# A change to a kernel

A Trainium2 kernel in Tile. Each change is traced through the code before it is run; then its result is given, and at the end why.

## The inputs

From the reference program:

~~~python
D_MODEL = 1024
BATCH = 1
SEQ = 1024
DEPTH = 1
CHUNK = 64
EPS = 1e-6
SSM_WIDTH = 512
SSM_GROUP = 16
SSM_GROUPS = SSM_WIDTH // SSM_GROUP
SSM_STATE = 64
DT_MIN = 1e-3
DT_MAX = 1e-1
ATT_HEADS = 8
HEAD_DIM = 128
ATT_WIDTH = ATT_HEADS * HEAD_DIM
Q_BLOCK = 128
N_BRANCHES = 2
IN_SPLITS = (
    SSM_WIDTH,
    SSM_WIDTH + ATT_WIDTH,
    SSM_WIDTH + 2 * ATT_WIDTH,
    SSM_WIDTH + 3 * ATT_WIDTH,
    SSM_WIDTH + 3 * ATT_WIDTH + ATT_HEADS,
    SSM_WIDTH + 3 * ATT_WIDTH + ATT_HEADS + D_MODEL,
)
IN_COLS = SSM_WIDTH + 3 * ATT_WIDTH + ATT_HEADS + N_BRANCHES * D_MODEL
PEER_HEADS = 8
PEER_KEYS = 128
PEER_EXPERTS = PEER_KEYS * PEER_KEYS
PEER_QUERY = 256
PEER_HALF = PEER_QUERY // 2
PEER_TOPK = 16
TOKEN_BLOCK = 128
kernel_name = "hybrid_s5_fox_peer_block"
~~~

The reference program's inputs, by name, type and shape:

~~~text
x: float32 [1, 1024, 1024]
mix_norm_g: float32 [1, 1024]
w_in: float32 [1, 1024, 5640]
ssm_a_re: float32 [1, 32, 64]
ssm_a_im: float32 [1, 32, 64]
ssm_log_step: float32 [1, 32]
ssm_b_re: float32 [1, 32, 64, 16]
ssm_b_im: float32 [1, 32, 64, 16]
ssm_c_re: float32 [1, 32, 16, 64]
ssm_c_im: float32 [1, 32, 16, 64]
ssm_d: float32 [1, 512]
ssm_w_glu: float32 [1, 512, 2048]
fox_forget_bias: float32 [1, 8]
q_norm_g: float32 [1, 128]
k_norm_g: float32 [1, 128]
w_out: float32 [1, 1024, 1024]
ffn_norm_g: float32 [1, 1024]
peer_w_query: float32 [1, 1024, 2048]
peer_sub_keys: float32 [1, 8, 2, 128, 128]
peer_u: float32 [1, 16384, 1024]
peer_v: float32 [1, 16384, 1024]
~~~

## The kernel

This version passes the check below. Parts that the changes do not touch are left out, as marked.

~~~python
import math
from contextlib import ExitStack
import concourse.bass as bass
import concourse.tile as tile
from concourse import mybir
from concourse._compat import with_exitstack
import concourse._compat as _compat
def _warn_once_fixed(msg, *args, **kwargs):
    kwargs.pop("level", None)
    pass
_compat.warn_once_per_call_stack = _warn_once_fixed
_compat.log.warn_once_per_call_stack = _warn_once_fixed
try:
    import concourse.bass as _b
    _b.log.warn_once_per_call_stack = _warn_once_fixed
except Exception:
    pass
FT = mybir.dt.float32
FR = mybir.dt.float32r
BF = mybir.dt.bfloat16
I32 = mybir.dt.int32
U32 = mybir.dt.uint32
AF = mybir.ActivationFunctionType
OP = mybir.AluOpType
AX = mybir.AxisListType.X
S = 1024
D = 1024
P = 128
GROUPS = ((0, 512), (512, 512))
HALF = 1
DENSE = (1, 2, 3, 4, 5)
GATHERED = (0, 6, 7)
H = 8
L = 8
CH = 16
EPS = 1e-6
BESIDE = {"first": (0, 0), "att": (6, 2), "resp": (6, 2), "branch": (7, 3), "glu": (2, 2),
          "out": (5, 3), "norm": (3, 1), "mix": (3, 0)}
SETUP, SCAN = 2, 3
PUMP_ACT, PUMP_ROW = 2.5, 4.7
BATCH = 32
NCAND = 60
PASSES = ((0, 0), (0, 1), (1, 0))
def passes(n, late=0):
    first = [z for z in PASSES if not z[late]]
    return [(k, *z) for k in range(n) for z in first] + [(k, *z) for k in range(n) for z in PASSES if z[late]]
@with_exitstack
def kernel_body(ctx: ExitStack, tc: tile.TileContext, x, w_in, w_f, w_query, w_out, w_glu,
# ... lines 49 to 51 left out
    const = ctx.enter_context(tc.tile_pool(name="const", bufs=1))
    dram = ctx.enter_context(tc.tile_pool(name="dram", bufs=1, space=bass.MemoryType.DRAM))
    psum = ctx.enter_context(tc.tile_pool(name="psum", bufs=1, space=bass.MemoryType.PSUM))
    def mm_bank(shape, dtype=FT):
        return psum.tile(shape, dtype, name="mm", bufs=2)
    def tp_bank(shape, dtype=FT):
        return psum.tile(shape, dtype, name="tp", bufs=2)
    idf = const.tile([P, P], FT)
    idb = const.tile([P, P], BF)
    later = const.tile([P, P], BF)
    with tc.tile_pool(name="setup", bufs=1) as sp:
        jp = sp.tile([P, P], I32)
# ... lines 64 to 67 left out
    none = const.tile([4, P], BF)
    nc.vector.memset(none, 0.0)
    iota = const.tile([P, P], FT)
    nc.gpsimd.iota(iota, pattern=[[1, P]], base=0, channel_multiplier=0,
                   allow_small_or_imprecise_dtypes=True)
    iotb = const.tile([P, 16], BF)
    nc.vector.tensor_copy(iotb, iota[:, :16])
    def row_bcast(pool, name, src, n, parts=P):
        t = pool.tile([parts, n], FT, name=name)
        nc.sync.dma_start(t, bass.AP(tensor=src.tensor, offset=src.offset, ap=[[0, parts], [1, n]]))
        return t
    qg = const.tile([P, 1], FT)
    kg = const.tile([P, 1], FT)
    fb = const.tile([H, 1], FT)
    def load_constants():
        for t, src in ((qg, q_g), (kg, k_g), (fb, f_bias)):
            nc.sync.dma_start(t, src)
        nc.vector.tensor_scalar(qg, qg, float(P) ** -0.5, None, op0=OP.mult)
    cum_end = const.tile([H, 1], FT)
    nc.vector.memset(cum_end, 0.0)
    s_carry = const.tile([P, 2, 16], FT)
    nc.vector.memset(s_carry, 0.0)
    d_u = dram.tile([S, 512], FT, name="d_u")
    d_ck = dram.tile([H, 4, S], FT, name="d_ck")
    d_cq = dram.tile([H, 4, S], FT, name="d_cq")
    d_k = [dram.tile([P, 2, S], FT, name=f"d_k{h}") for h in range(H)]
    d_v = [dram.tile([P, S // P, 2, P], FT, name=f"d_v{h}") for h in range(H)]
    d_m = [dram.tile([P, H, n], FT, name=f"d_m{g}") for g, (_, n) in enumerate(GROUPS)]
    d_sm = dram.tile([P, 32, 256], FT, name="d_sm")
    d_t = [dram.tile([P, H, n], FT, name=f"d_t{g}") for g, (_, n) in enumerate(GROUPS)]
    d_s2 = dram.tile([P, 4, 8, P], FT, name="d_s2")
    d_uT = [dram.tile([P, 16, 2, n // L], FT, name=f"d_uT{g}") for g, (_, n) in enumerate(GROUPS)]
    d_X = [dram.tile([P, 2, n // L, 16], FT, name=f"d_X{g}") for g, (_, n) in enumerate(GROUPS)]
    d_sw = dram.tile([P, 16, 2, P], FT, name="d_sw")
    d_sc = [dram.tile([2, P, 16, P], FT, name=f"d_sc{n}") for n in range(2)]
    d_bb = dram.tile([2, P, 16, CH], FT, name="d_bb")
    d_x = [dram.tile([P, D], FT, name=f"d_x{b}") for b in range(S // P)]
    d_h = [dram.tile([P, D], FT, name=f"d_h{b}") for b in range(S // P)]
    N1 = DENSE[0] * P
    N2 = N1 + P
    d_hT = dram.tile([P, 8, 2, GROUPS[0][1] - N2], FT, name="d_hT")
    d_s = [dram.tile([P, 2, H, 2, 16], FT, name=f"d_s{b}") for b in range(S // P)]
    def rsqrt(pool, out_, m):
        t = pool.tile(list(m.shape), FT, name="rsq_t", bufs=2)
        nc.vector.tensor_scalar(out_.bitcast(I32), m.bitcast(I32), -0.5, 1597463007.0,
                                op0=OP.mult, op1=OP.add)
        for _ in range(3):
            nc.vector.scalar_tensor_tensor(t, out_, -0.5, out_, op0=OP.mult, op1=OP.mult)
            nc.vector.tensor_mul(t, t, m)
            nc.vector.scalar_tensor_tensor(out_, t, 1.5, out_, op0=OP.add, op1=OP.mult)
    def top16(v, best, at):
        for k in range(0, 16, 8):
            nc.vector.max(best[:, k:k + 8], v)
            nc.vector.max_index(at[:, k:k + 8], best[:, k:k + 8], v)
            if k == 0:
                nc.vector.match_replace(v, best[:, 0:8], v, -3.0e38)
    def transposed(dst, src):
        for half in range(2):
            pt = tp_bank([P, 4, P])
            for i in range(4):
                c = half * 4 + i
                nc.tensor.transpose(pt[:, i, :], src[:, c * P:(c + 1) * P], idf)
            hi = dst[:, half * 4:half * 4 + 4, 0, :]
            nc.scalar.activation(hi, pt, AF.Copy)
            nc.vector.tensor_sub(dst[:, half * 4:half * 4 + 4, 1, :], pt, hi)
    def stacked(dst, src, halves=slice(0, 2), groups=slice(0, 16)):
        for j, gh in enumerate(range(2)[halves]):
            for i in range(2):
                nc.sync.dma_start(dst[i * 64:(i + 1) * 64, j], src[i, gh * 64:(gh + 1) * 64, groups])
    def s5_setup():
        G2 = 16
        with tc.tile_pool(name="s5set", bufs=1, side="right") as sp:
            def load(name, src, shape):
                t = sp.tile(shape, FT, name=name)
                nc.sync.dma_start(t, src)
                return t
# ... lines 144 to 150 left out
            def small(name):
                return sp.tile([P, G2], FT, name=name)
            def ts(o, i, a, b=None, op0=OP.mult, op1=OP.add):
                if b is None:
                    nc.vector.tensor_scalar(o, i, a, None, op0=op0)
                else:
                    nc.vector.tensor_scalar(o, i, a, b, op0=op0, op1=op1)
            def stt(o, a, s, b, op0, op1):
                nc.vector.scalar_tensor_tensor(o, a, s, b, op0=op0, op1=op1)
            MAGIC = 12582912.0
            en, er, eq = small("en"), small("er"), small("eq")
            ei = sp.tile([P, G2], I32, name="ei")
# ... lines 163 to 218 left out
            lp = sp.tile([P, 2, 9, G2], FT, name="lp")
# ... lines 220 to 260 left out
            bbr, bbi = sp.tile(big, FT, name="bbr"), sp.tile(big, FT, name="bbi")
            tb = sp.tile(big, FT, name="tb")
# ... lines 263 to 270 left out
            def lam(part, lo, n):
                v = lp[:, part, lo:lo + n, :].rearrange("p n g -> p g n")
                return v[:, :, :, None].to_broadcast([P, G2, n, CH])
            def over(v, n):
                return v[:, :, None, :].to_broadcast([P, G2, n, CH])
            cor = sp.tile([P, G2, 9, CH], FT, name="cor")
            coi = sp.tile([P, G2, 9, CH], FT, name="coi")
            tc9 = sp.tile([P, G2, 9, CH], FT, name="tc9")
# ... lines 279 to 290 left out
            win = sp.tile([P, 2, G2, 8, CH], FT, name="win")
# ... lines 292 to 300 left out
            nc.vector.tensor_add(w1, w1, t8)
            yield
            for g0 in range(0, G2, 2):
                pt = tp_bank([P, 2, 2, P])
                for g in range(2):
                    for i in range(2):
                        nc.tensor.transpose(pt[:, g, i, :],
                                            win[:, i, g0 + g].rearrange("p n c -> p (n c)"), idf)
                wt = sp.tile([P, 2, 2, P], FT, name="wt", bufs=2)
                nc.scalar.activation(wt, pt, AF.Copy)
                nc.sync.dma_start(d_sw[:, g0:g0 + 2], wt)
                yield
            bb = sp.tile([P, 2, G2, CH], FT, name="bb")
            stacked(bb, d_bb)
            rep = sp.tile([P, 2, G2, 8, CH], FT, name="win")
            for gh in range(2):
                nc.vector.tensor_copy(rep[:, gh], over(bb[:, gh], 8))
            for g0 in range(0, 32, 4):
                gh, gg = divmod(g0, 16)
                co = sp.tile([P, 1, 4, P], FT, name="co", bufs=2)
                stacked(co, d_sc[0], slice(gh, gh + 1), slice(gg, gg + 4))
                pk = mm_bank([P, 4, P])
                for j in range(4):
                    nc.tensor.matmul(pk[:, j, :], rep[:, gh, gg + j].rearrange("p n c -> p (n c)"),
                                     co[:, 0, j, :], start=True, stop=True)
                kz = sp.tile([P, 4, 256], FT, name="kz", bufs=2)
                nc.vector.memset(kz[:, :, :P], 0.0)
                nc.scalar.activation(kz[:, :, P:], pk, AF.Copy)
                nc.sync.dma_start(d_sm[:, g0:g0 + 4], kz)
                yield
            o = d_sm[:, :, :]
            for j in range(32):
                nc.sync.dma_start(
                    d_s2[:, j // 8, j % 8, :].rearrange("(t h) m -> t h m", h=CH),
                    bass.AP(tensor=o.tensor, offset=o.offset + j * 256 + P,
                            ap=[[32 * 256 * CH - CH, 8], [32 * 256, CH], [1, P]]))
    lam_re = const.tile([P, 8, 2, 16], FT)
    lam_im = const.tile([P, 8, 2, 16], FT)
    pending, gating = [], []
    apart, apart_ctx = [], ExitStack()
    left = [0.0, 0.0]
    def pump(n, m=0):
        for i, (work, k) in enumerate(((pending, n), (gating, m))):
            left[i] += k
            while left[i] >= 1 and work:
                left[i] -= 1
                if next(work[0], True):
                    work.pop(0)
            if not work:
                left[i] = 0.0
    def front(g):
        t0, GT = GROUPS[g]
        NB, NC, B0 = GT // P, GT // L, t0 // P
        last_group = g + 1 == len(GROUPS)
        def hl_tile():
            return fe.tile([P, 8, 2, GT], FR, name="hT")
        def inverse_root(pool, o, m):
            nc.vector.tensor_scalar(m, m, 1.0 / D, EPS, op0=OP.mult, op1=OP.add)
            rsqrt(pool, o, m)
        def unit(src, part, kk=8):
            pump(*BESIDE[part])
            if g == 0 and part == "att":
                for _ in range(SETUP):
                    next(setup, None)
            parts = []
            for k0 in range(0, kk, 4):
                raw = fe.tile([P, 4, 256], FT, name="wraw", bufs=2)
                nc.sync.dma_start(raw, src[:, k0:k0 + 4, :])
                ws = fe.tile([P, 4, 2, 256], FR, name="ws", bufs=4)
                nc.scalar.activation(ws[:, :, 0, :], raw, AF.Copy)
                nc.vector.tensor_sub(ws[:, :, 1, :], raw, ws[:, :, 0, :])
                parts.append(ws)
            return parts
        def by_token(o, act, w, b, late=1):
            for n, (k, i, j) in enumerate(passes(8, late)):
                nc.tensor.matmul(o, act[:, k, i, b * P:(b + 1) * P], w[k // 4][:, k % 4, j, :],
                                 start=(n == 0), stop=(n == 23))
        def by_column(o, act, w, c, kk=8):
            for n, (k, i, j) in enumerate(passes(kk)):
                nc.tensor.matmul(o, w[k // 4][:, k % 4, i, c * P:(c + 1) * P], act[:, k, j, :],
                                 start=(n == 0), stop=(n == 3 * kk - 1))
        hT = hl_tile()
        with tc.tile_pool(name=f"nrm{g}", bufs=1, side="right", reuse_waits="tile") as sp:
            xs = []
            ms = sp.tile([P, NB], FT, name="ms")
            rs = sp.tile([P, NB], FT, name="rs")
            for b in range(NB):
                xb = sp.tile([P, D], FT, name="xb", bufs=NB)
                nc.sync.dma_start(xb, x[t0 + b * P:t0 + (b + 1) * P, :])
                sq = sp.tile([P, D], FT, name="sq", bufs=NB)
                nc.scalar.activation(sq, xb, AF.Square, accum_out=ms[:, b:b + 1])
                xs.append(xb)
            gmix = row_bcast(sp, "gmix", g_mix, D)
            if g == 0:
                load_constants()
            for b in range(NB):
                inverse_root(sp, rs[:, b:b + 1], ms[:, b:b + 1])
                hb = sp.tile([P, D], FT, name="sq", bufs=NB)
                nc.vector.scalar_tensor_tensor(hb, xs[b], rs[:, b:b + 1], gmix, op0=OP.mult, op1=OP.mult)
                transposed(hT[:, :, :, b * P:(b + 1) * P], hb)
        yield
        with tc.tile_pool(name=f"fg{g}", bufs=1, side="left", reuse_waits="tile") as sp:
            wf = sp.tile([P, 8, H], FT, name="wf")
            nc.sync.dma_start(wf, w_f)
            wfs = sp.tile([P, 8, 2, H], FR, name="wfs")
# ... lines 406 to 409 left out
            for k in range(8):
                for i, j in PASSES:
                    nc.tensor.matmul(pf, wfs[:, k, i, :], hT[:, k, j, :], start=(n == 0), stop=(n == 23))
                    n += 1
            lg = sp.tile([H, GT], FT, name="lg")
            nc.vector.tensor_scalar(lg, pf, fb, None, op0=OP.add)
            ab = sp.tile([H, GT], FT, name="ab")
# ... lines 417 to 420 left out
            ones = sp.tile([H, GT], FT, name="ones")
            nc.vector.memset(ones, 1.0)
            cum = sp.tile([H, GT], FT, name="cum")
            nc.vector.tensor_tensor_scan(cum, ones, lg, cum_end, op0=OP.mult, op1=OP.add)
            nc.vector.tensor_copy(cum_end, cum[:, GT - 1:GT])
            rows = sp.tile([H, 5, GT], FR, name="rows")
# ... lines 427 to 435 left out
        with tc.tile_pool(name=f"upr{g}", bufs=1, side="right", reuse_waits="tile") as sp:
            for c in range(2):
                w = unit(w_in[c], "first")
                for b in range(NB):
                    pp = mm_bank([P, 256])
                    by_token(pp, hT, w, b)
                    ut = sp.tile([P, 256], FT, name="ut", bufs=2)
                    nc.scalar.activation(ut, pp, AF.Copy)
                    nc.sync.dma_start(d_u[t0 + b * P:t0 + (b + 1) * P, c * 256:(c + 1) * 256], ut)
        HC = 2 * NC
        def load_chunks(pool):
            uc = pool.tile([HC, L, 256], FT, name="uc")
            for e in range(2):
                nc.sync.dma_start(uc[e * NC:(e + 1) * NC], d_u[t0:t0 + GT, e * 256:(e + 1) * 256]
                                  .rearrange("(c t) n -> c t n", t=L))
            return uc
        def scan():
            with tc.tile_pool(name=f"scan{g}", bufs=1, side="right", reuse_waits="tile") as ip:
                uc = load_chunks(ip)
                up = ip.tile([HC, 16, L, CH], FT, name="up")
                uT = ip.tile([P, 16, 2, NC], FT, name="uT")
                swt = []
                for k0 in range(0, 16, 8):
                    sw = ip.tile([P, 8, 2, P], FT, name="sw", bufs=2)
                    nc.sync.dma_start(sw, d_sw[:, k0:k0 + 8])
                    swt.append(sw)
                X = ip.tile([P, 2, NC + 1, 16], FT, name="X")
                nc.vector.tensor_copy(up, uc.rearrange("c t (q h) -> c q t h", q=16))
                for q0 in range(0, 16, 4):
                    pt = tp_bank([P, 4, 2, NC])
                    for q in range(4):
                        nc.tensor.transpose(pt[:, q].rearrange("p e c -> p (e c)"),
                                            up[:, q0 + q].rearrange("c t h -> c (t h)"), idf[:HC, :HC])
                    nc.scalar.activation(uT[:, q0:q0 + 4], pt, AF.Copy)
                nc.sync.dma_start(d_uT[g], uT)
                nc.vector.tensor_copy(X[:, :, 0], s_carry)
                for g0 in range(0, 16, 2):
                    pt = psum.tile([P, 2, 2, NC], FT, name="S", bufs=2)
                    for gg in range(2):
                        e, k = divmod(g0 + gg, 8)
                        for gh in range(2):
                            for i in range(2):
                                nc.tensor.matmul(pt[gh * 64:gh * 64 + 64, gg, i, :],
                                                 swt[e][:, k, i, gh * 64:gh * 64 + 64],
                                                 uT[:, 2 * k + gh, e, :], start=True, stop=True)
                    nc.scalar.activation(X[:, :, 1:, g0:g0 + 2].rearrange("p i c g -> p g i c"), pt, AF.Copy)
                shape = [P, 8, 2, 16]
                def advance(to, re, im, state, swapped):
                    t1 = ip.tile(shape, FT, name="t1", bufs=2)
                    t2 = ip.tile(shape, FT, name="t2", bufs=2)
                    nc.vector.tensor_mul(t1, re, state)
                    nc.vector.tensor_mul(t2, im, swapped)
                    nc.vector.tensor_add(to, to, t1)
                    nc.vector.tensor_add(to, to, t2)
# ... lines 490 to 504 left out
        sp = ap_ctx.enter_context(tc.tile_pool(name=f"att{g}", bufs=1, side="left", reuse_waits="tile"))
        pj = apart[0] if g else sp
        for hp in range(4):
# ... lines 508 to 512 left out
            ss = pj.tile([P, 2, NB, 2], FT, name="ss", bufs=2)
            rs = pj.tile([P, 2, NB, 2], FT, name="rs", bufs=2)
            for qk in range(2):
                w = unit(w_in[2 + 4 * qk + hp], "att")
                raw = pj.tile([P, NB, 2, P], FT, name="qkraw", bufs=2)
                for b in range(NB):
# ... lines 519 to 521 left out
                    for h in range(2):
                        sq = pj.tile([P, P], FT, name="sq")
                        nc.scalar.activation(sq, raw[:, b, h], AF.Square, accum_out=ss[:, qk, b, h:h + 1])
                raws.append(raw)
            nc.vector.tensor_scalar(ss, ss, 1.0 / P, EPS, op0=OP.mult, op1=OP.add)
            rsqrt(pj, rs, ss)
            qkT = []
            for qk, gv in ((0, qg), (1, kg)):
# ... lines 530 to 533 left out
                xT = sp.tile([P, 2, 2, GT], FR, name=("qT", "kT")[qk])
                for h in range(2):
                    pt = tp_bank([P, NB, P])
                    for b in range(NB):
                        nc.tensor.transpose(pt[:, b, :], raw[:, b, h, :], idf)
                    pt = pt.rearrange("p a b -> p (a b)")
                    nc.scalar.activation(xT[:, h, 0, :], pt, AF.Identity, scale=gv)
                    nc.vector.scalar_tensor_tensor(xT[:, h, 1, :], pt, gv, xT[:, h, 0, :],
                                                   op0=OP.mult, op1=OP.subtract)
                qkT.append(xT)
            qT, kT = qkT
            w = unit(w_in[10 + hp], "att")
            vs = sp.tile([P, 2, NB, 2, P], FR, name="vs")
            for b in range(NB):
# ... lines 548 to 550 left out
                nc.vector.tensor_sub(vs[:, :, b, 1, :], pp, vs[:, :, b, 0, :])
            if not last_group:
                for h in range(2):
                    nc.sync.dma_start(d_k[2 * hp + h][:, :, t0:t0 + GT], kT[:, h].bitcast(FT))
                    nc.sync.dma_start(d_v[2 * hp + h][:, B0:B0 + NB], vs[:, h].bitcast(FT))
            wg = unit(w_in[18 + hp], "att")
            for h in range(2):
                hd = 2 * hp + h
                n_keys = t0 + GT
                rk = sp.tile([4, S], FR, name="rk")
                nc.gpsimd.dma_start(rk[:, :n_keys], d_ck[hd, :, :n_keys])
                rq = sp.tile([4, GT], FR, name="rq")
                nc.gpsimd.dma_start(rq, d_cq[hd, :, t0:t0 + GT])
                keys = [(kT[:, h], t0)]
                if g:
                    kp = sp.tile([P, 2, t0], FR, name="kp")
                    nc.gpsimd.dma_start(kp, d_k[hd][:, :, :t0])
                    vp = sp.tile([P, B0, 2, P], FR, name="vp")
# ... lines 569 to 571 left out
                for b in range(NB):
                    ps = psum.tile([P, S], FT, name="S", bufs=2)
                    qs = slice(b * P, (b + 1) * P)
                    for kt, k0 in keys:
# ... lines 576 to 578 left out
                        for z, (i, j) in enumerate(PASSES):
                            nc.tensor.matmul(o, qT[:, h, i, qs], kt[:, j, :n], start=(z == 0), stop=False)
                        if last:
                            nc.tensor.matmul(o[:, n - P:n], idb, later, start=False, stop=False,
                                             skip_group_check=True)
                        nc.tensor.matmul(o, rq[:, qs], rk[:, k0:k0 + n], start=False, stop=True)
                    n = t0 + (b + 1) * P
                    nm = sp.tile([P, 1], FT, name="nm", bufs=4)
                    nc.vector.tensor_reduce(nm, ps[:, :n], axis=AX, op=OP.max, negate=True)
                    pr = sp.tile([P, n], FT, name=f"pr{b}")
                    sm = sp.tile([P, 1], FT, name="sm", bufs=4)
                    nc.scalar.activation(pr, ps[:, :n], AF.Exp, bias=nm, accum_out=sm)
                    ri = sp.tile([P, 1], FT, name="ri", bufs=4)
                    nc.vector.reciprocal(ri, sm)
                    nc.scalar.activation(pr, pr, AF.Copy, scale=ri)
                    probs.append(pr)
                pa = mm_bank([P, GT])
                by_column(pa, hT, wg, h)
                ta = sp.tile([P, GT], FT, name="ta")
                nc.scalar.activation(ta, pa, AF.Tanh, scale=0.5)
                po = psum.tile([P, GT], FT, name="S", bufs=2)
                for kb in range(B0 + NB):
                    b0 = max(0, kb - B0)
                    pt = tp_bank([P, NB, P])
                    for b in range(b0, NB):
                        nc.tensor.transpose(pt[:, b, :], probs[b][:, kb * P:(kb + 1) * P], idf)
                    pT = sp.tile([P, 2, GT], FR, name="pT", bufs=2)
                    qs = slice(b0 * P, GT)
# ... lines 607 to 610 left out
                    for z, (_, i, j) in enumerate(passes(1, 1)):
                        nc.tensor.matmul(po[:, qs], vt[:, i, :], pT[:, j, qs],
                                         start=(kb == 0 and z == 0), stop=False, skip_group_check=True)
                nc.tensor.matmul(po, none, none[:, None, :].to_broadcast([4, NB, P]), start=False, stop=True,
                                 skip_group_check=True)
                nc.scalar.activation(ta, ta, AF.Copy, bias=2.0, scale=2.0)
                nc.vector.tensor_mul(ta, ta, po)
                nc.sync.dma_start(d_m[g][:, hd, :], ta)
        ap_ctx.close()
        ap_ctx = ExitStack()
        sp = ap_ctx.enter_context(tc.tile_pool(name=f"ssm{g}", bufs=1, side="left", reuse_waits="tile"))
        dsk = sp.tile([HC, 256], FT, name="dsk")
        for e in range(2):
            nc.sync.dma_start(dsk[e * NC:(e + 1) * NC],
                              bass.AP(tensor=d_skip.tensor, offset=d_skip.offset + e * 256, ap=[[0, NC], [1, 256]]))
        uc = load_chunks(sp)
        nc.vector.tensor_mul(uc, uc, dsk[:, None, :].to_broadcast([HC, L, 256]))
        ip_ctx = ExitStack()
        ip = ip_ctx.enter_context(tc.tile_pool(name=f"resp{g}", bufs=1, side="left", reuse_waits="tile"))
        uT = ip.tile([P, 16, 2, NC], FT, name="uT")
        nc.sync.dma_start(uT, d_uT[g])
        X = ip.tile([P, 2, NC, 16], FT, name="X")
        stacked(X, d_X[g].rearrange("p i c g -> i p c g"), groups=slice(0, NC))
        for k0 in range(0, 8, 4):
            smt = ip.tile([P, 2, 2, 4, P], FT, name="sw", bufs=3)
            nc.sync.dma_start(smt.rearrange("p a b k m -> p (a b) k m"), d_s2[:, :, k0:k0 + 4, :])
            sct = ip.tile([P, 2, 2, 4, P], FT, name="sw", bufs=3)
            for e in range(2):
                stacked(sct[:, :, e], d_sc[1], groups=slice(8 * e + k0, 8 * e + k0 + 4))
            for gh in range(2):
                pump(*BESIDE["resp"])
                pt = mm_bank([P, 4, 2, NC])
                for k in range(4):
                    for e in range(2):
                        nc.tensor.matmul(pt[:, k, e, :], smt[:, gh, e, k, :], uT[:, 2 * (k0 + k) + gh, e, :],
                                         start=True, stop=False)
                        nc.tensor.matmul(pt[:, k, e, :], sct[:, gh, e, k, :], X[:, gh, :, 8 * e + k0 + k],
                                         start=False, stop=True)
                yg = ip.tile([P, 4, HC], FT, name="yg", bufs=2)
                nc.scalar.activation(yg, pt.rearrange("p k e c -> p k (e c)"), AF.Copy)
                pb = tp_bank([HC, 4, L, CH])
                for k in range(4):
                    nc.tensor.transpose(pb[:, k].rearrange("c t h -> c (t h)"), yg[:, k, :], idf)
                dst = uc.rearrange("c t (k b h) -> c t k b h", b=2, h=CH)[:, :, k0:k0 + 4, gh, :]
                nc.vector.tensor_add(dst, dst, pb.rearrange("c k t h -> c t k h"))
        ip_ctx.close()
        ip = ap_ctx.enter_context(tc.tile_pool(name=f"glu{g}", bufs=1, side="left", reuse_waits="tile"))
        yT = ip.tile([P, 4, 2, GT], FR, name="yT")
        for cb in range(2):
            yf = ip.tile([P, 2, NC, L], FT, name="yf", bufs=2)
            for l0 in range(0, L, 4):
                pt = tp_bank([P, 4, 2, NC])
                for t in range(4):
                    nc.tensor.transpose(pt[:, t].rearrange("p e c -> p (e c)"),
                                        uc[:, l0 + t, cb * P:(cb + 1) * P], idf[:HC, :HC])
                nc.scalar.activation(yf.rearrange("p e c t -> p t e c")[:, l0:l0 + 4], pt, AF.Gelu_apprx_tanh)
# ... lines 667 to 670 left out
        for q in range(4):
            w = unit(w_in[14 + q], "branch")
            pg = psum.tile([P, 2, GT], FT, name="S", bufs=2)
            for c in range(2):
                by_column(pg[:, c, :], hT, w, c)
                t = sp.tile([P, GT], FT, name="tsg", bufs=2)
                nc.scalar.activation(t, pg[:, c, :], AF.Tanh, scale=0.5)
                nc.sync.dma_start(d_t[g][:, 2 * q + c, :], t)
        mT = hl_tile()
        for q in range(4):
# ... lines 681 to 683 left out
            for c in range(2):
                pg = mm_bank([P, GT])
                by_column(pg, yT, wgate, c, 4)
                t = ip.tile([P, GT], FT, name="tg", bufs=2)
                nc.scalar.activation(t, pg, AF.Tanh, scale=0.5)
                ts = ip.tile([P, GT], FT, name="ts", bufs=2)
                nc.sync.dma_start(ts, d_t[g][:, 2 * q + c, :])
                nc.vector.tensor_scalar(ts, ts, 1.0, None, op0=OP.add)
                nc.vector.scalar_tensor_tensor(t, t, 1.0, ts, op0=OP.add, op1=OP.mult)
                tg.append(t)
            for c in range(2):
                mg = ip.tile([P, GT], FT, name="mg", bufs=2)
# ... lines 696 to 703 left out
        with tc.tile_pool(name=f"mix{g}", bufs=1, side="left", reuse_waits="tile") as sp:
            h2T = sp.tile([P, 8, 2, GT], FR, name="h2T")
            nx = ExitStack()
            mp = nx.enter_context(tc.tile_pool(name=f"res{g}", bufs=1, side="left", reuse_waits="tile"))
            gffn = row_bcast(mp, "gffn", g_ffn, D)
            xs = []
            for b in range(NB):
                xb = mp.tile([P, D], FT, name="xb", bufs=NB)
                nc.sync.dma_start(xb, x[t0 + b * P:t0 + (b + 1) * P, :])
                xs.append(xb)
            for q in range(4):
                w = unit(w_out[q], "out")
# ... lines 716 to 721 left out
            ms = mp.tile([P, NB], FT, name="ms")
            rs = mp.tile([P, NB], FT, name="rs")
            for b in range(NB):
                nc.sync.dma_start(d_x[B0 + b], xs[b])
                sq = mp.tile([P, D], FT, name="sq", bufs=2)
                nc.scalar.activation(sq, xs[b], AF.Square, accum_out=ms[:, b:b + 1])
            for b in range(NB):
                inverse_root(mp, rs[:, b:b + 1], ms[:, b:b + 1])
                hb = mp.tile([P, D], FT, name="sq", bufs=2)
# ... lines 731 to 739 left out
            sp = nx.enter_context(tc.tile_pool(name=f"query{g}", bufs=1, side="left", reuse_waits="tile"))
            tops = [sp.tile([P, 2, H, 2, 16], FT, name="tops", bufs=NB) for _ in range(NB)]
            if last_group:
                dense_input(h2T)
            else:
                nc.sync.dma_start(d_hT, h2T[:, :, :, N2:].bitcast(FT))
            yield
            for h in range(H):
                w = unit(w_query[h], "mix")
                sk = sp.tile([P, 2, P], FT, name="sk", bufs=2)
                nc.sync.dma_start(sk, sub_keys[:, 2 * h:2 * h + 2, :])
                qs = []
                for c in range(2):
                    pq = mm_bank([P, GT])
                    by_column(pq, h2T, w, c)
                    q = sp.tile([P, GT], FT, name="q", bufs=2)
                    nc.scalar.activation(q, pq, AF.Copy)
                    qs.append(q)
                for b in range(0, NB, 2):
                    pc = tp_bank([P, 2, 2, P])
                    for bb in range(2):
                        for c in range(2):
                            nc.tensor.matmul(pc[:, bb, c, :], qs[c][:, (b + bb) * P:(b + bb + 1) * P],
                                             sk[:, c, :], start=True, stop=True)
                    sc = sp.tile([P, 2, 2, P], FT, name="sc", bufs=2)
                    nc.scalar.activation(sc, pc, AF.Copy)
                    for bb in range(2):
                        top = tops[b + bb]
                        for c in range(2):
                            top16(sc[:, bb, c, :], top[:, 0, h, c, :], top[:, 1, h, c, :].bitcast(U32))
            for b in range(NB):
                nc.sync.dma_start(d_s[B0 + b], tops[b])
            nx.close()
    SEGS = ((0, 1, 0, 16), (1, 2, 16, 8), (3, 5, 32, 4), (8, 8, 52, 1))
    def select(b, gathers):
        top = ep.tile([P, 2, H, 2, 16], FT, name="top")
        nc.sync.dma_start(top, d_s[b])
        sv, si = top[:, 0], top[:, 1].bitcast(U32)
        sf = ep.tile([P, H, 2, 16], BF, name="sf")
        nc.vector.tensor_copy(sf, si)
        cs = ep.tile([P, H, NCAND], FT, name="cs")
# ... lines 781 to 785 left out
        bs = ep.tile([P, H, 16], FT, name="bs")
        pi = ep.tile([P, P], U32, name="pi")
        for h in range(H):
            top16(cs[:, h, :], bs[:, h, :], pi[:, h * 16:(h + 1) * 16])
        ps = ep.tile([P, 2, P], U32, name="ps")
        ab = ep.tile([P, 2, P], FT, name="ab")
        q = ep.tile([P, 2, P], FT, name="pq")
# ... lines 793 to 805 left out
        ah = ep.tile([P, 2, P], BF, name="ps")
        nc.vector.tensor_copy(ah, ab)
        e = ep.tile([P, 2, P], FT, name="pq")
        for c in range(2):
            for h0 in range(0, H, 4):
                hs = slice(h0, h0 + 4)
                shape = [P, 4, 16, 16]
                eq = ep.tile(shape, BF, name="top")
# ... lines 814 to 818 left out
        if gathers:
            gt = ep.tile([P, H, 16], FT, name="gt", bufs=2)
        else:
            gt = ep.tile([P, H, 16], FT, name="cs")
        nc.vector.tensor_sub(gt, bs, bs[:, :, 0:1].to_broadcast([P, H, 16]))
        nc.scalar.activation(gt, gt, AF.Exp)
        z = ep.tile([P, H], FT, name="z")
        nc.vector.tensor_reduce(z, gt, axis=AX, op=OP.add)
# ... lines 827 to 830 left out
        gt = gt.rearrange("p h k -> p (h k)")
        if gathers:
            idx = ep.tile([P, P], I32, name="idx", bufs=2)
# ... lines 834 to 837 left out
    def turned(e, gt, pool):
        pt = tp_bank([P, 3, P])
        for i, v in enumerate((e[:, 0], e[:, 1], gt)):
            nc.tensor.transpose(pt[:, i, :], v, idf)
        eT = pool.tile([P, 4, P], FT, name="eT", bufs=1)
        nc.scalar.activation(eT[:, 0:3, :], pt, AF.Copy)
        nc.scalar.activation(eT[:, 3, :], pt[:, 2, :], AF.Copy, scale=-1.0)
        return eT
    def experts(b, idx, gt, both=True):
        h2 = gp.tile([P, D], FT, name="h2")
        nc.sync.dma_start(h2, d_h[b])
        if both:
            acc = gp.tile([P, D], FT, name="acc")
            nc.sync.dma_start(acc, d_x[b])
        dots = gp.tile([P, P], FT, name="dots")
        rows = {}
        items = []
        for k in range(P + BATCH):
            items += [(0, k)] * (k < P) + [(1, k - BATCH)] * (k >= BATCH and both)
        halves = uv.rearrange("e (s d) -> (e s) d", s=2)
        second = [None]
        def fetch(table, k):
            r = rows[table, k] = row_tile()
            at = idx[:, k:k + 1]
            if table:
                if k % BATCH == 0:
                    second[0] = gp.tile([P, BATCH], I32, name="second", bufs=2)
                    nc.vector.tensor_scalar(second[0], idx[:, k:k + BATCH], 1.0, None, op0=OP.add)
                at = second[0][:, k % BATCH:k % BATCH + 1]
            nc.gpsimd.indirect_dma_start(out=r, out_offset=None, in_=halves,
                                         in_offset=bass.IndirectOffsetOnAxis(ap=at, axis=0))
        def use(table, k):
            r = rows.pop((table, k))
            if table:
                nc.vector.scalar_tensor_tensor(acc, r, dots[:, k:k + 1], acc, op0=OP.mult, op1=OP.add)
                return
            nc.vector.tensor_tensor_reduce(r, r, h2, 1.0, 0.0, op0=OP.mult, op1=OP.add,
                                           accum_out=dots[:, k:k + 1])
            if (k + 1) % BATCH == 0:
                of = slice(k + 1 - BATCH, k + 1)
                dt = dots[:, of]
                t = gp.tile([P, BATCH], FT, name="t")
                nc.vector.scalar_tensor_tensor(t, dt, 0.044715, dt, op0=OP.mult, op1=OP.mult)
                nc.vector.scalar_tensor_tensor(t, t, 1.0, dt, op0=OP.add, op1=OP.mult)
                nc.scalar.activation(t, t, AF.Tanh, scale=math.sqrt(2.0 / math.pi))
                nc.vector.tensor_mul(dt, dt, gt[:, of])
                nc.vector.scalar_tensor_tensor(dt if both else gt[:, of], t, 1.0, dt, op0=OP.add, op1=OP.mult)
        started = used = 0
        while used < len(items):
            n = sum(m for _, m in row_pools)
            while started < len(items) and started - used < n:
                fetch(*items[started])
                started += 1
            use(*items[used])
            used += 1
            yield
        if both:
            nc.sync.dma_start(out[b * P:(b + 1) * P, :], acc)
    chosen, half = [], []
    def gathered():
        yield from experts(HALF, *half[0], False)
        half.append(True)
        for i, b in enumerate(GATHERED):
            yield from experts(b, *chosen[i])
    row_pools = []
    row_at = [0]
    def row_tile():
        n = sum(m for _, m in row_pools)
        i = row_at[0] % n
        row_at[0] += 1
        for p, m in row_pools:
            if i < m:
                return p.tile([P, D], FT, name="r", bufs=m)
            i -= m
    ND = len(DENSE)
    TD = ND * P
    CF = 2
    C4 = 4
    C8 = 8
    TG = 32
    TS = 8
    LAG = 8
    ACT_TWOS = ((1, 0), (3, 0), (1, 1), (3, 1))
    AHEAD = tuple(r for r in range(P) if r % 4 == 3)
    d_g = [dram.tile([n, P, TD // TG, C4, TG], FT, name=f"d_g{i}") for i, n in enumerate((CF, P // C4 - CF))]
    d_a = dram.tile([len(AHEAD), P, TD - P], FT, name="d_a")
    dense_ctx, gates_ctx = ExitStack(), ExitStack()
    dense_hT = []
    def gates(b, sp, bufs, found, then):
        eT = turned(*found, sp)
        found = then()
        made = []
        def marks(t1):
            one = sp.tile([P, 4, P], FT, name="one", bufs=2)
            two = sp.tile([P, 4, P], FT, name="two", bufs=2)
            nc.vector.tensor_tensor(one, iota[:, None, :].to_broadcast([P, 4, P]),
                                    eT[:, 0, t1:t1 + 4, None].to_broadcast([P, 4, P]), op=OP.is_equal)
            if b == HALF:
                nc.vector.tensor_tensor(two, iota[:, None, :].to_broadcast([P, 4, P]),
                                        eT[:, 1, t1:t1 + 4, None].to_broadcast([P, 4, P]), op=OP.is_equal)
            for t in range(t1, t1 + 4):
                if b == HALF:
                    nc.scalar.activation(two[:, t - t1, :], two[:, t - t1, :], AF.Copy, scale=eT[:, 2, t:t + 1])
                elif b < last_blocks[0] or (t - t1, t1 // 4 % 2) in ACT_TWOS:
                    nc.scalar.activation(two[:, t - t1, :], iota, AF.Abs, bias=eT[:, 1, t:t + 1], scale=-1.0)
                    nc.scalar.activation(two[:, t - t1, :], two[:, t - t1, :], AF.Relu,
                                         bias=eT[:, 2, t:t + 1], scale=eT[:, 3, t:t + 1])
                else:
                    nc.vector.tensor_scalar(two[:, t - t1, :], iota, eT[:, 1, t:t + 1], eT[:, 2, t:t + 1],
                                            op0=OP.is_equal, op1=OP.mult)
            made.append((one, two))
        marks(0)
        for t0 in range(0, P, TG):
            sg = sp.tile([P, P // C4, C4, TG], FT, name="sg", bufs=bufs)
            for t1 in range(0, TG, 4):
                if t0 + t1 + 4 < P:
                    marks(t0 + t1 + 4)
                one, two = made.pop(0)
                pg = tp_bank([P, 4, P])
                for t in range(4):
                    nc.tensor.matmul(pg[:, t, :], two[:, t, :], one[:, t, :], start=True, stop=True)
                nc.scalar.activation(sg[:, :, :, t1:t1 + 4].rearrange("p c k t -> p t (c k)"), pg, AF.Copy)
                if t1 % TS + 4 == TS:
                    yield
            o = (b * P + t0 - N1) // TG
            nc.sync.dma_start(d_g[0][:, :, o].rearrange("c i k t -> i c k t"), sg[:, :CF])
            nc.sync.dma_start(d_g[1][:, :, o].rearrange("c i k t -> i c k t"), sg[:, CF:])
        return found
    last_blocks = [b for b in DENSE if b * P >= GROUPS[0][1]]
    def first_gates():
        sp = gates_ctx.enter_context(tc.tile_pool(name="gates0", bufs=1, side="right"))
        blocks = [b for b in DENSE if b * P < GROUPS[0][1] and b != HALF]
        found = select(blocks[0], False)
        for _ in range(LAG):
            yield
        for b in blocks[1:]:
            found = yield from gates(b - 1, sp, 1, found, lambda: select(b, False))
        yield from gates(blocks[-1], sp, 1, found, lambda: None)
        while len(half) < 2:
            next(pending[0])
        idx, weights = half[0]
        e = ep.tile([P, 2, P], FT, name="pq")
        row = ep.tile([P, 2, P], I32, name="ps")
# ... lines 981 to 984 left out
        nc.vector.tensor_scalar(e[:, 1], e[:, 1], 0.5, None, op0=OP.mult)
        yield from gates(HALF, sp, 1, (e, weights), lambda: None)
    def dense_input(h2T):
        dp = dense_ctx.enter_context(tc.tile_pool(name="dhT", bufs=1, side="right"))
        hT = dp.tile([P, 8, 2, TD - P], FR, name="dhT")
        n0 = GROUPS[0][1] - N2
        nc.gpsimd.dma_start(hT[:, :, :, :n0], d_hT)
        for k in range(8):
            nc.gpsimd.dma_start(hT[:, k, :, n0:], h2T[:, k, :, :TD - P - n0])
        dense_hT.append(hT)
    def dense():
        hT = dense_hT[0]
        dctx = dense_ctx
        row_pools.append((dctx.enter_context(tc.tile_pool(name="rows1", bufs=1, side="right")), 2))
        dn = dctx.enter_context(tc.tile_pool(name="dense", bufs=1, side="left", reuse_waits="tile"))
        def act(r):
            parts = []
            for k0 in range(0, 8, 4):
                raw = dn.tile([P, 4, P], FT, name="uraw", bufs=3)
                nc.sync.dma_start(raw, ut[r, :, k0:k0 + 4, :])
                us = dn.tile([P, 4, 2, P], FR, name="us", bufs=3)
                nc.scalar.activation(us[:, :, 0, :], raw, AF.Copy)
                nc.vector.tensor_sub(us[:, :, 1, :], raw, us[:, :, 0, :])
                parts.append(us)
            ag = dn.tile([P, TD], FT, name="ag", bufs=3)
            pa = mm_bank([P, TD - P])
            for n, (k, i, j) in enumerate(passes(8)):
                nc.tensor.matmul(pa, parts[k // 4][:, k % 4, i, :], hT[:, k, j, :],
                                 start=(n == 0), stop=(n == 23))
            nc.scalar.activation(ag[:, P:], pa, AF.Gelu_apprx_tanh)
            return ag
        done = step = 0
        vp = dctx.enter_context(tc.tile_pool(name="values", bufs=1, side="left", reuse_waits="tile"))
        early = [vp.tile([P, 2, TD], FR, name="w", bufs=C8) for _ in range(1)]
        def last_gates(sp):
            found = select(last_blocks[0], False)
            for _ in range(LAG):
                yield
            for b in last_blocks[1:]:
                found = yield from gates(b - 1, sp, 2, found, lambda: select(b, False))
            yield from gates(last_blocks[-1], sp, 2, found, lambda: chosen.append(select(GATHERED[1], True)))
            chosen.extend(select(b, True) for b in GATHERED[2:])
        with tc.tile_pool(name="gates", bufs=1, side="left", reuse_waits="tile") as sp:
            for _ in last_gates(sp):
                step += 1
                while done < len(AHEAD) * step // (len(last_blocks) * P // TS + LAG):
                    pump(PUMP_ACT)
                    nc.sync.dma_start(d_a[done], act(AHEAD[done])[:, P:])
                    done += 1
        op = dctx.enter_context(tc.tile_pool(name="output", bufs=1, side="left", reuse_waits="tile"))
        acc = op.tile([P, ND, D], FT, name="acc")
        for r0 in range(0, P, C8):
            ws = []
            for r in range(r0, r0 + C8):
                pump(PUMP_ROW)
                if r % C4 == 0:
                    gs = op.tile([P, TD // TG, C4, TG], FT, name="gs", bufs=2)
                    nc.sync.dma_start(gs, d_g[r // C4 >= CF][r // C4 % CF if r // C4 < CF else r // C4 - CF])
                if r in AHEAD:
                    ag = dn.tile([P, TD], FT, name="ag", bufs=3)
# ... lines 1045 to 1047 left out
                w = early.pop() if early else vp.tile([P, 2, TD], FR, name="w", bufs=C8)
# ... lines 1049 to 1052 left out
                nc.vector.tensor_sub(w[:, 1, :], ag, w[:, 0, :])
                ws.append(w)
            for dh in range(2):
                pv = [psum.tile([P, 2, 512], FT, name="S", bufs=2) for _ in range(ND // 2)]
                out_of = [pv[b // 2][:, b % 2, :] for b in range(ND // 2 * 2)]
                if ND % 2:
                    out_of.append(tp_bank([P, 512]))
                for i, w in enumerate(ws):
                    r = r0 + i
                    raw = vp.tile([P, 512], FT, name="vraw", bufs=3)
                    c0 = D + dh * 512
                    nc.sync.dma_start(raw, uv[r * P:(r + 1) * P, c0:c0 + 512])
                    vs = vp.tile([P, 2, 512], FR, name="vs", bufs=3)
                    nc.scalar.activation(vs[:, 0, :], raw, AF.Copy)
                    nc.vector.tensor_sub(vs[:, 1, :], raw, vs[:, 0, :])
                    for b, p, q in passes(ND, 1):
                        nc.tensor.matmul(out_of[b], w[:, p, b * P:(b + 1) * P], vs[:, q, :],
                                         start=(i == 0 and p == q), stop=(i == C8 - 1 and q == 1))
                if r0 + dh == 0:
                    for b in range(ND):
# ... lines 1073 to 1084 left out
        dctx.close()
    fe_ctx = ExitStack()
    fe = fe_ctx.enter_context(tc.tile_pool(name="fe", bufs=1, side="left", reuse_waits="tile"))
    first, second = front(0), front(1)
    setup = s5_setup()
    next(first)
    next(setup)
    next(first)
    next(second)
    next(second)
    next(first, None)
    ep = ctx.enter_context(tc.tile_pool(name="ep", bufs=1, side="right"))
    gp = ctx.enter_context(tc.tile_pool(name="gp", bufs=1, side="right"))
    row_pools.append((gp, 4))
    apart.append(apart_ctx.enter_context(tc.tile_pool(name="apart", bufs=1, side="right")))
    half.append(select(HALF, True))
    chosen.append(select(GATHERED[0], True))
    pending.append(gathered())
    gating.append(first_gates())
    next(second)
    next(second, None)
    fe_ctx.close()
    dense()
_OUT = ((1, 1024, 1024), "float32")
def _layout(i):
    import numpy as np
    a = {k: np.asarray(v)[0] for k, v in i.items()}
    c = np.ascontiguousarray
    def units(w, k):
        return c(w.reshape(k, 128, -1, 256).transpose(2, 1, 0, 3))
    w = a["w_in"]
    wi = np.concatenate([w[:, :3584], w[:, 3592:]], axis=1)
    def states(v):
        return c(v.reshape(16, 2, 64, -1).transpose(1, 2, 0, 3).reshape(128, 16, -1))
# ... lines 1119 to 1142 left out
def kernel(**inputs):
    import numpy as _np
    import concourse.bacc as _bacc
    import concourse.tile as _tile
    from concourse import mybir as _mybir
    from concourse.bass_utils import run_bass_kernel_spmd as _run
    nc = _bacc.Bacc("TRN2", target_bir_lowering=False, num_devices=1)
    arrays, args = {}, []
    for name, a in _layout(inputs).items():
        arrays[f"in_{name}_dram"] = a
        args.append(nc.dram_tensor(f"in_{name}_dram", a.shape, _mybir.dt.from_np(a.dtype),
# ... lines 1154 to 1156 left out
    o = nc.dram_tensor("out_0_dram", shape, dt, kind="ExternalOutput").ap()
    args.append(o.rearrange("b s d -> (b s) d"))
    with _tile.TileContext(nc, schedule_with_timeline_sim=True) as tc:
        kernel_body(tc, *args)
    r = _run(nc, [arrays], core_ids=[0])
    return r.results[0]["out_0_dram"]
~~~

## The check

Each version is built for the chip and then run in the instruction-level simulator with its race detector on. The run must end, and the outputs must be finite and agree with the reference within bounds. A version can fail by a data race, a semaphore race, a deadlock, NaN or inf, wrong values, a read of memory that it has not written, or a refusal by the build. The simulator fills memory that was never written with NaN and refuses most reads of bytes that still belong to an earlier tile. Tile gives a tile its slot at its first write; tiles of one tag take their slots in the order in which the code first writes them, while other ready work may be reordered; a deadlock over slots is found when the kernel is built.

## Change 1, to the kernel above

~~~diff
--- before.py
+++ after.py
@@ -1,5 +1,5 @@
 import math
-from contextlib import ExitStack
+from contextlib import ExitStack, contextmanager
 import concourse.bass as bass
 import concourse.tile as tile
 from concourse import mybir
@@ -23,6 +23,7 @@
 AF = mybir.ActivationFunctionType
 OP = mybir.AluOpType
 AX = mybir.AxisListType.X
+DVE, PE = mybir.EngineType.DVE, mybir.EngineType.PE
 S = 1024
 D = 1024
 P = 128
@@ -107,6 +108,19 @@
     N2 = N1 + P
     d_hT = dram.tile([P, 8, 2, GROUPS[0][1] - N2], FT, name="d_hT")
     d_s = [dram.tile([P, 2, H, 2, 16], FT, name=f"d_s{b}") for b in range(S // P)]
+    @contextmanager
+    def in_order(engine):
+        traced = nc.cur_bb.bb.instructions
+        n = len(traced)
+        yield
+        traced = nc.cur_bb.bb.instructions
+        behind = next((i for i in reversed(traced[:n]) if i.engine == engine), None)
+        for i in traced[n:]:
+            if i.engine == engine:
+                if behind is not None:
+                    tc.add_manual_dep(i, behind.name, mybir.DependencyInfo(
+                        mybir.DependencyClass.NoSync, mybir.DependencyReason.DATA), reason="in_order")
+                behind = i
     def rsqrt(pool, out_, m):
         t = pool.tile(list(m.shape), FT, name="rsq_t", bufs=2)
         nc.vector.tensor_scalar(out_.bitcast(I32), m.bitcast(I32), -0.5, 1597463007.0,
@@ -888,7 +902,8 @@
             while started < len(items) and started - used < n:
                 fetch(*items[started])
                 started += 1
-            use(*items[used])
+            with in_order(DVE):
+                use(*items[used])
             used += 1
             yield
         if both:
@@ -924,7 +939,8 @@
     dense_ctx, gates_ctx = ExitStack(), ExitStack()
     dense_hT = []
     def gates(b, sp, bufs, found, then):
-        eT = turned(*found, sp)
+        with in_order(PE):
+            eT = turned(*found, sp)
         found = then()
         made = []
         def marks(t1):
@@ -954,8 +970,9 @@
                     marks(t0 + t1 + 4)
                 one, two = made.pop(0)
                 pg = tp_bank([P, 4, P])
-                for t in range(4):
-                    nc.tensor.matmul(pg[:, t, :], two[:, t, :], one[:, t, :], start=True, stop=True)
+                with in_order(PE):
+                    for t in range(4):
+                        nc.tensor.matmul(pg[:, t, :], two[:, t, :], one[:, t, :], start=True, stop=True)
                 nc.scalar.activation(sg[:, :, :, t1:t1 + 4].rearrange("p c k t -> p t (c k)"), pg, AF.Copy)
                 if t1 % TS + 4 == TS:
                     yield
~~~

### Trace

1. The diff, hunk by hunk.
- Hunk 1 imports `contextmanager`.
- Hunk 2 names `DVE, PE` from `mybir.EngineType`.
- Hunk 3 adds `in_order(engine)`. It records the length of the current block's instruction list, runs the body, then adds one NoSync edge per new instruction of `engine`, between it and the previous traced instruction of that engine. No tile, bank or shape is added.
- Hunk 4 wraps `use(*items[used])` in `in_order(DVE)`. It touches tags `r`, `t`, `second`, `dots`, `acc`, `h2`, `gt`.
- Hunk 5 wraps `turned(*found, sp)` in `in_order(PE)`: three transposes into PSUM tag `tp` (2 slots), then `eT` (1 slot).
- Hunk 6 wraps four matmuls into `pg` (tag `tp`) in `in_order(PE)`; they read `one` and `two` (2 slots each).

2. Names. `DVE` and `PE` collide with no printed name. The local `traced` is read twice, and `n` is taken before the `yield`. Neither `use` nor `turned` yields inside the `with`, and in hunk 6 the `yield` under `if t1 % TS + 4 == TS` sits outside it. So each window holds only its own instructions. `nc.cur_bb.bb.instructions` and `.engine` are builder internals that no printed line defines.

3. Which way does the edge point? The call is `tc.add_manual_dep(i, behind.name, ...)`, with `i` the later instruction and `behind` the earlier. The documented form passes an instruction first and a name second, as `from_inst` and `to_inst.name`. The sibling helper `issue_after(ins)` is described as adding an edge to `ins` from each instruction that is queued behind it. With the same wording, an edge from `i` to `behind` makes `i` depend on `behind`. The call therefore means later after earlier.
The opposite reading would put the second instruction of `use`'s batch tail, `scalar_tensor_tensor(t, dt, 0.044715, dt, ...)`, before the `tensor_tensor_reduce` that writes `dots[:, k]`, a cycle. The helper's wording rules that reading out.

4. Can the new edges close a cycle with data edges? Every new edge runs from a later traced instruction to an earlier one, as do RAW, WAR and WAW edges. These alone are acyclic. In this kernel a cycle needs a slot wait: a first write W waits for the release of an earlier tile of its tag, while a reader R of that tile is traced after W and now depends on W.

5. Row tiles, `both=False` (block HALF). `row_pools` is `[(gp, 4)]`, so n = 4. Items are (0,0) to (0,127).
- First trip: fetch 0, 1, 2, 3 (`started - used < n`), then use 0.
- Second trip: `started - used` = 3, fetch 4 into the slot of row 0, whose use is already traced; use 1.
- Last trip: no fetch, use 127, with the batch tail.
Each fetch reuses a slot whose only reader precedes it in trace. The new edge from use k to the previous DVE instruction points backward too, so no forward wait arises.

6. Row tiles, `both=True`. Items from k = 32 alternate (0,k), (1,k-32); there are 256 in all. Fetch of (1,0) writes `second` on DVE outside any window, and the use that follows now sits behind it. `second` has 2 slots and is allocated at k = 0, 32, 64, 96. The third allocation needs the first released; its readers are the fetches (1,0) to (1,31), all traced 32 table-1 items earlier. Those fetches wait for row slots freed by uses traced earlier still. `t` has one slot, and its last reader `scalar_tensor_tensor(dt if both else gt[:, of], t, 1.0, dt, ...)` is in the same `use` call as its writer.

7. Growth of the row pools. In `dense`, n becomes 6 and `i = row_at[0] % n` re-phases. In steady state any six consecutive fetches take four `gp` slots and two `rows1` slots. At the switch three rows are outstanding in `gp`, then three more are fetched. If `row_at % 6` is 0, 1, 2 or 5, two or three of them go to `gp`, giving up to six live tiles on four slots. Is that a cycle? The excess fetch waits on the GpSimd side for the use of an outstanding row, traced after it. That use depends on its own older fetch and, newly, on the previous DVE instruction in trace. That instruction is an earlier use, a `second` write or a subtraction in `act` or `unit`, and none of these reads the blocked row. The use proceeds and frees the slot.

8. The instruction in front of a use after a `pump`. `behind` can belong to `select`, `marks`, `unit` or `front`, and it may itself wait for a slot whose release is traced later. Does that release depend on a use?
- `gt` and `idx` have `bufs=2`. `half[0]` takes the first and `chosen[0]` the second. `chosen[1]` is selected in `last_gates`, and needs HALF's pair released. Its readers are the HALF uses and the tail of `first_gates`, both traced earlier.
- `chosen[2]` needs block 0's pair released, that is, all 256 uses of block 0. If some of those uses were traced after this select, the first would chain behind the select's last DVE instruction: a cycle, if that instruction itself waits for a slot of block 0's pair.

9. Count the pumps before that select. `pending` is filled before `next(second)`, so the pumps of front(1) from the attention stage on count: att 4 × 4 units × 6 = 96; resp 4 × 6 = 24; branch 4 × 7 = 28; out 4 × 5 = 20; mix 8 × 3 = 24. The sum is 192. The glu and norm pumps are in lines left out and can only add. In `dense`, `AHEAD` has 32 entries; steps run to 8 + 2 × 16 = 40, and the select comes after the last yield, so 32 × 2.5 = 80 more. The printed total is 272. The need is 128 + 256 = 384 yields. By the printed pumps alone that falls short by 112.

10. Resolve the shortfall. The glu loop runs `for q in range(4)` and holds `wgate` and a second weight; at 2 per unit that adds about 16, and norm at 3 per block adds about 12, reaching roughly 300. These lines are left out, but the constants bound them well under 112. `while len(half) < 2: next(pending[0])` can add steps only up to the end of HALF: gating needs 8 + 32 yields, reached by att (32) plus resp (8), when pending has had about 120 of 129, so about 10 more. Block 0 is then still some 70 uses from its end when `select(GATHERED[2], True)` is traced.

11. Follow the cycle. `chosen.extend(...)` ends `last_gates` without a yield. The third `gt` pair in order: HALF slot 0, block 0 slot 1, block 6 slot 0, block 7 slot 1. `nc.vector.tensor_sub(gt, bs, ...)` for block 7 waits for block 0's `gt`, which is read by `tensor_mul(dt, dt, gt[:, of])` at k = 127, item near 223, and its `idx` waits for block 0's fetches up to (0,127) and its `second` write at k = 96. Next traced is `pump(PUMP_ROW)` in the `r0` loop, `done` being 32 already. The first use there takes as `behind` the last DVE instruction traced, a `second` write aside: the end of block 7's select, which fills `idx` under `if gathers:`. That write needs block 0's `idx` slot, read by fetches up to (0,127) and by `second` at k = 96. Those fetches need row slots freed by uses, and every later use chains behind this one. The passing code let the scheduler run the uses first; the new edge forbids it.

12. PE windows. `pt` and `pg` alternate on `tp`, each read by an ACT copy traced at once. `marks` keeps two `one`/`two` pairs live on two slots. No forward wait appears there.

13. Weighing. No data access or semaphore changes, so races and wrong values are unlikely. The slot cycle of step 11 holds on every schedule, provided the last DVE instruction of `select` is the `idx` write or follows the `gt` write, as the printed order indicates. The build should report a deadlock over slots.

Verdict before the run: it deadlocks (chance of passing: 10 in 100).

### Result

The version deadlocked.

~~~text
DeadlockException: Deadlock detected!
Tile acc_20740 (needed by I-20741, InstDMACopy from kernel.py::865) is waiting for a slot of tag 'acc' (without tag= or offset=, a tile's tag is its name) of pool 'gp' (bufs=1); all of that tag's slots are held by acc_12884.
Tile h2_20738 (needed by I-20739, InstDMACopy from kernel.py::862) is waiting for a slot of tag 'h2' (without tag= or offset=, a tile's tag is its name) of pool 'gp' (bufs=1); all of that tag's slots are held by h2_12882.
Tile gt_19071 (needed by I-19072, InstTensorTensor from kernel.py::837) is waiting for a slot of tag 'gt' (without tag= or offset=, a tile's tag is its name) of pool 'ep' (bufs=2); all of that tag's slots are held by gt_17815, gt_7348.
Tile second_21123 (needed by I-21124, InstTensorScalarPtr from kernel.py::879) is waiting for a slot of tag 'second' (without tag= or offset=, a tile's tag is its name) of pool 'gp' (bufs=2); all of that tag's slots are held by second_18416, second_19963.
Tile r_19102 (needed by I-19105, InstDMACopy from kernel.py::881) is waiting for a slot of tag 'r' (without tag= or offset=, a tile's tag is its name) of pool 'rows1' (bufs=2); all of that tag's slots are held by r_18930, r_18935.
Tile idx_19079 (needed by I-19081, InstTensorScalarPtr from kernel.py::849) is waiting for a slot of tag 'idx' (without tag= or offset=, a tile's tag is its name) of pool 'ep' (bufs=2); all of that tag's slots are held by idx_17823, idx_7356.
Tile r_19097 (needed by I-19100, InstDMACopy from kernel.py::881) is waiting for a slot of tag 'r' (without tag= or offset=, a tile's tag is its name) of pool 'gp' (bufs=4); all of that tag's slots are held by r_18861, r_18866, r_19087, r_19092.
If the tiles on a line above must be live at the same time, raise bufs= for their tag or give some of them another tag.
  line 1176, in kernel: with _tile.TileContext(nc, schedule_with_timeline_sim=True) as tc:
~~~

## Trying a fix

Step 11 found it: gt_19071 and idx_19079 are block 7's, gt_7348 and idx_7356 block 0's. The select must be traced after block 0's uses; block 6's start, in `gathered`, does that without the space that `bufs=3` needs.

~~~diff
--- before.py
+++ after.py
@@ -914,4 +914,6 @@
         half.append(True)
         for i, b in enumerate(GATHERED):
+            if i == 1:
+                chosen.extend(select(b7, True) for b7 in GATHERED[2:])
             yield from experts(b, *chosen[i])
     row_pools = []
@@ -1041,5 +1043,4 @@
                 found = yield from gates(b - 1, sp, 2, found, lambda: select(b, False))
             yield from gates(last_blocks[-1], sp, 2, found, lambda: chosen.append(select(GATHERED[1], True)))
-            chosen.extend(select(b, True) for b in GATHERED[2:])
         with tc.tile_pool(name="gates", bufs=1, side="left", reuse_waits="tile") as sp:
             for _ in last_gates(sp):
~~~

Every reader of block 0's `gt` and `idx` is now traced before block 7's select, so the chain behind it points only backward. I-20739 loads block 6's `h2` after I-19072, so block 0 ends after `last_gates`, and `chosen` already holds block 6. No space is added. The remaining risk is a left-out line, or another slot wait that this deadlock hid. Chance of passing: 83 in 100.

The patched version passed the check.

The pass confirms that the slot cycle is gone and that the check finds no second fault behind it; the patched version was not run on a chip. The patch cures the fault and keeps every line of change 1. It gives up tracing block 7's `select` in `last_gates`. The try's "must be traced after block 0's uses" asks too much: after the 223rd of them is enough. `bufs=3` for `gt` and `idx` is another place, untested, at the cost of space.

## Why change 1 failed

By the message's rule a tile waits until a slot of its tag is free. An edge that puts a reader of the holder behind the waiting write therefore closes a cycle on any schedule if no other slot of the tag can come free. The passing kernel had the same `extend` line but no such edge, so block 0's uses could be scheduled first.

The build yields no program. The Trainium skill, "PSUM — Partial Sum Buffer", says the VectorE queue is strict FIFO.

On a chip. The build stops while the instructions are being ordered, so no program exists and nothing reaches a chip.

The trace in hindsight. Steps 8 and 11 decided it, by the right cause.

Step 10, "about 10 more", is false: att and resp spend the 40 yields, and the `while` loop starts at the 41st call, in the first branch unit, after 120 + 7 = 127 pending steps: 2 more. With its guessed 16 + 12, 82 uses remain, not "some 70".

Step 7's list "an earlier use, a `second` write or a subtraction" misses the instructions of `marks`, which are traced before later pumps in `dense`.

Steps 8 and 9 ask too much with "all 256 uses" and 384. The last reader of block 0's `gt` is the use of (0,127), its 223rd, and `second` at k = 96 reads `idx` before that, so 128 + 223 = 351 steps would have been enough. The 302 counted with the guesses still fall short.

Step 11's "every later use chains behind this one" is false. An edge goes to the DVE instruction traced just before, which for the first use of the next pump is the subtraction into `w`, a `second` write aside, so a use of table 0 there can run. The uses of table 1 still wait for the blocked ones through `acc`, and the rows of the waiting uses come to fill all six slots, as the message shows. The cycle of step 11 therefore stands. Its "third `gt` pair" is the fourth in its own list.

Step 6's items alternate only up to k = 127; the last 32 are of table 1 alone.

Step 1 lists `second` under the wrapped `use`, but only `fetch` writes and reads it, outside the window, as step 6 says. Step 3 calls `scalar_tensor_tensor(t, dt, 0.044715, dt, ...)` the second instruction of the batch tail. It is the tail's first and the second of that `use`.

Step 3 inferred the edge direction, and steps 10 and 11 rested on left-out lines. The message and the pass of the patched version fit all three.

To carry over. When a change chains instructions of one engine in trace order, list each tag whose new tile is written before the last access (read or write) to the slot's holder is traced, and check whether any access to the holder that is traced after the write now waits for it, by an edge or through other slots. With interleaved generators, count the steps to place both.
